# Hybrid layer: bidirectional state scan, gated channel mixing, feed-forward, modulated normalization

A Trainium2 kernel in Tile, and a series of changes to it. Each change is traced through the code, then its result is given.

The kernel treats 1152 tokens as nine chunks of 128 or three slices of 384, with channels on the partitions, and forms most large products from fp32 operands split into a high and a low F32R part, three matmuls per pair. A first phase computes the modulation vectors, the first norm and the mixing values; a second streams the input projection through convolutions into a per-group scan with forward and backward states; later phases do the output projection and a blocked feed-forward. Generators in `work`, advanced by `tick` between matmuls, interleave side jobs with the main stream, and `wait_for` keys in `done` hold a job's code back until another job's code has been written. Tiles come from tagged pools with fixed slot counts, and semaphores follow from the recorded accesses. PSUM is at first divided into four `acc` banks, two `tp` banks, one `S` bank and one `y` bank.

## The inputs

The reference program's inputs, by name, type and shape:

~~~text
x_prompt: float32 [1, 128, 1024]
x_sample: float32 [1, 1024, 1024]
state_ssd: float32 [1, 1, 2, 16, 64, 128]
c: float32 [1, 1024]
c_ctx: float32 [1024]
w_ada: float32 [1, 1024, 6144]
b_ada: float32 [1, 6144]
norm1_g: float32 [1, 1024]
w_in: float32 [1, 1024, 5152]
conv_w: float32 [1, 5, 2048]
conv_b: float32 [1, 2048]
dt_bias: float32 [1, 2, 16]
A_log: float32 [1, 2, 16]
d_skip: float32 [1, 16]
ssd_norm_g: float32 [1, 1024]
cm_ln_g: float32 [1, 1024]
cm_ln_b: float32 [1, 1024]
cm_w_s: float32 [1, 8, 128, 128]
cm_b_s: float32 [1, 8, 128]
w_out: float32 [1, 2048, 1024]
norm2_g: float32 [1, 1024]
w_ff1: float32 [1, 1024, 4096]
w_ff2: float32 [1, 4096, 1024]
final_norm_g: float32 [1024]
~~~

## The kernel

This version passes the check below. Parts that the changes do not touch are left out, as marked.

~~~python
from contextlib import ExitStack
import concourse.bass as bass
import concourse.tile as tile
from concourse import mybir
from concourse.masks import make_identity
from concourse._compat import with_exitstack
F32 = mybir.dt.float32
F32R = mybir.dt.float32r
AF = mybir.ActivationFunctionType
ALU = mybir.AluOpType
AX = mybir.AxisListType
P = 128
D = 1024
KD = 8
TP = 128
TS = 1024
T = TP + TS
NT = T // P
SL = 384
NS = T // SL
NH = 16
EPS = 1e-6
DFF = 4096
NV = 352
FB = 2
NEG = -1.0e9
_COLS = [("b_ada", 48), ("norm1_g", 8), ("norm2_g", 8), ("ssd_norm_g", 8), ("final_norm_g", 8), ("conv_b", 16),
         ("cm_ln_g", 8), ("cm_ln_b", 8), ("c", 8), ("c_ctx", 8), ("d_skip", 8), ("conv_w", 80)]
NCOL = sum(n for _, n in _COLS)
N_PM = 4
LAG_CONV = 4
Y_WEIGH = 3
Y_ST1 = 1
Y_ST2 = 2
Y_FWD = 1
Y_CHUNK = 2
Y_ADA = 3
AT_ADA = 27
AT_ROW = 8
FIRST = 7
LAG_MIX = 8
LAG_DECAY = 8
AT_N = (9, 14)
M_W2 = 4
AT_C = (1, 4)
AHEAD = 1
LO_DVE = "z"
MATS_AT = (0, 4, 8)
U_AT = (0, 2, 5, 7, 8)
TB = 288
NQ = T // (2 * TB)
NB = DFF // P // 4 - 1
SLOT = ((0, 3), (1, 2))
BANK = {6: 0, 1: 1, 2: 1, 5: 2, 3: 2, 7: 3, 4: 3}
W_OF = {1: 6, 2: 0, 4: 1, 5: 2, 6: 3, 7: 4, 3: 5}
H_OF = {1: 0, 2: 1, 3: 2, 5: 3, 6: 4, 7: 5, 4: 6}
RAW = ((0,1), (1,0), (0, 1))
W0 = (((0, 2),), ((2, 3), (3, 4)), ((4, 6),), ((6, 8),))
KG = ((0, 3), (3, 6), (6, 8))
def cut(c0, c1):
    if c0 < TP < c1:
        return [(c0, TP, 0), (TP, c1, 1)]
    return [(c0, c1, int(c0 >= TP))]
def parts(s):
    return cut(s * SL, (s + 1) * SL)
def scols(s):
    return slice(s * SL, (s + 1) * SL)
def cc(c):
    return slice(c * P + 4, c * P + 4 + P) if c else slice(0, P)
@with_exitstack
def hybrid_layer(ctx, tc, i, y_out, st_out):
    nc = tc.nc
    PS = bass.MemoryType.PSUM
    PE = mybir.EngineType.PE
    cst = ctx.enter_context(tc.tile_pool(name="cst", bufs=1))
    dr = ctx.enter_context(tc.tile_pool(name="dr", bufs=1, space=bass.MemoryType.DRAM))
    held = ExitStack()
    wp = held.enter_context(tc.tile_pool(name="wp", bufs=2, reuse_waits="tile"))
    hp = held.enter_context(tc.tile_pool(name="hp", bufs=6, reuse_waits="tile"))
    pm = held.enter_context(tc.tile_pool(name="pm", bufs=N_PM, space=PS, reuse_waits="tile"))
    pq = held.enter_context(tc.tile_pool(name="pq", bufs=1, space=PS, reuse_waits="tile"))
    stack = ExitStack()
    pools = {}
    def phase(side="left", **sizes):
        nonlocal stack
        stack.close()
        stack = ExitStack()
        for nm in list(pools):
            if nm not in ("x1", "sq", "hid1"):
                del pools[nm]
        for nm, n in sizes.items():
            pools[nm] = stack.enter_context(tc.tile_pool(name=nm, bufs=n, side=side, reuse_waits="tile"))
    def tl(tag, name, shape, dtype=F32):
        return pools[tag].tile([P] + list(shape), dtype, tag=tag, name=name)
    def big(name, shape, dtype=F32):
        return tl("b", name, shape, dtype)
    def med(name, shape=(SL,)):
        return tl("m", name, shape)
    def hpair(name):
        return tuple(hp.tile([P, KD, SL], F32R, tag="h", name=f"{name}{x}") for x in "hl")
    def mps(name="acc", w=SL):
        return pm.tile([P, 512], F32, tag="acc", name=name)[:, :w]
    def bank(tag, name, shape):
        return pq.tile([P] + list(shape), F32, tag=tag, name=name, bufs={"tp": 2, "S": 1, "y": 5 - N_PM}[tag])
    xT_d = dr.tile([NS, P, KD, SL], F32, name="xT_d")
    mix_d = dr.tile([P, KD, T], F32, name="mix_d")
    xc_d = [dr.tile([P, T], F32, name=f"xc_d{k}") for k in range(KD)]
    y_d = [dr.tile([P, 2, T], F32, name=f"y_d{g}") for g in range(4)]
    yz_d = [dr.tile([P, T], F32, name=f"yz_d{k}") for k in range(KD)]
    ycm_d = [dr.tile([P, T], F32, name=f"ycm_d{k}") for k in range(KD)]
    sq_d = dr.tile([P, T], F32, name="sq_d")
    arow_d = dr.tile([NT, 32, P], F32, name="arow_d")
    x1_d = dr.tile([P, KD, T], F32, name="x1_d")
    hid_d = [dr.tile([NQ, 7, P, 2, 2, TB], F32, name=f"hid_d{n}") for n in range(NB)]
    end_d = [[dr.tile([P, 2, 2, TB], F32, name=f"end_d{t}{n}") for n in range(2)] for t in range(2 * NQ)]
    vec = cst.tile([P, NCOL], F32, name="vec")
    nc.sync.dma_start(vec, i["vec"])
    eps_t = cst.tile([P, 1], F32, name="eps_t")
    nc.vector.memset(eps_t, EPS)
    ones = cst.tile([P, P], F32, name="ones")
    nc.vector.memset(ones, 1.0)
    ident = cst.tile([P, P], F32, name="ident")
# ... lines 123 to 128 left out
    def vcols(nm):
        return vec[:, off[nm][0]:off[nm][0] + off[nm][1]]
    def vcol(nm, k):
        return vec[:, off[nm][0] + k:off[nm][0] + k + 1]
    modT = cst.tile([P, 48, 2], F32, name="modT")
    gain1 = cst.tile([P, KD, 2], F32, name="gain1")
    gain2 = cst.tile([P, KD, 2], F32, name="gain2")
    g_half = cst.tile([P, KD], F32, name="g_half")
    dtr, lcol, wst, atot = (cst.tile([P, NT, 32], F32, name=nm) for nm in ("dtr", "lcol", "wst", "atot"))
    def split(hi, lo, src, lo_eng):
        nc.scalar.copy(hi, src)
        lo_eng.tensor_tensor(out=lo, in0=src, in1=hi.bitcast(F32), op=ALU.subtract)
    def wtile(src, name, tag="w", lo_eng=None):
        if tag == "w":
            raw = wp.tile([P, KD, P], F32, tag="raw", name=name + "r", bufs=2)
            hi, lo = (wp.tile([P, KD, P], F32R, tag="w", name=name + x, bufs=4) for x in "hl")
        else:
            raw = tl(tag + "r", name + "r", (KD, P))
            hi, lo = (tl(tag, name + x, (KD, P), F32R) for x in "hl")
        nc.sync.dma_start(raw, src)
        split(hi, lo, raw, lo_eng or nc.gpsimd)
        return hi, lo
    def product(ps, w, act, beside=None):
        wh, wl = w
        ah, al = act
        n = 0
        for k in range(KD):
            for a, b in ((wh, ah), (wh, al), (wl, ah)):
                nc.tensor.matmul(ps, a[:, k, :], b[:, k, :], start=n == 0, stop=n == 3 * KD - 1)
                n += 1
                if beside and n % KD == 0:
                    beside()
    def rms_factor(reds, name):
        w = reds[0].shape[-1]
        ps = mps(name + "p", w)
        for n, r in enumerate(reds):
            nc.tensor.matmul(ps, ones, r, start=n == 0, stop=n == len(reds) - 1)
        rs = med(name + "s", (w,))
        nc.scalar.activation(rs, ps, AF.Sqrt, bias=eps_t, scale=1.0 / D)
        nc.vector.reciprocal(rs, rs)
        return rs
    def modulate(xk, s, gain, sh0, hs, rs, ks=range(KD)):
        c0 = s * SL
        for a, b, v in parts(s):
            r = slice(a - c0, b - c0)
            for k in ks:
                o = med("hn")[:, :b - a]
                nc.vector.scalar_tensor_tensor(out=o, in0=xk[k][:, r], scalar=gain[:, k, v:v + 1], in1=rs[:, r],
                                               op0=ALU.mult, op1=ALU.mult)
                nc.scalar.activation(hs[0][:, k, r], o, AF.Identity, bias=modT[:, sh0 + k, v:v + 1])
                nc.vector.scalar_tensor_tensor(out=hs[1][:, k, r], in0=o, scalar=modT[:, sh0 + k, v:v + 1],
                                               in1=hs[0][:, k, r].bitcast(F32), op0=ALU.add, op1=ALU.subtract)
    phase("right", b=14, vg=4, m=4, xm=2, wa=2, ws=2, tab=1, cond=1, am=1)
    tab = tl("tab", "tab", (320,))
    nc.sync.dma_start(tab, i["sincos"])
    cw = cst.tile([P, 80], F32, name="cw")
    nc.vector.tensor_scalar(out=cw, in0=vcols("conv_w"), scalar1=0.5, scalar2=None, op0=ALU.mult)
    cbh = cst.tile([P, 16], F32, name="cbh")
    nc.vector.tensor_scalar(out=cbh, in0=vcols("conv_b"), scalar1=0.5, scalar2=None, op0=ALU.mult)
    nc.vector.tensor_scalar(out=g_half, in0=vcols("ssd_norm_g"), scalar1=0.5, scalar2=None, op0=ALU.mult)
    cv = tl("cond", "cond", (KD, 32))
    nc.vector.memset(cv, 0.0)
    for v, nm in ((0, "c_ctx"), (1, "c")):
        th = cst.tile([P, KD], F32, name=f"th{v}")
        nc.scalar.activation(th, vcols(nm), AF.Tanh, scale=0.5)
        nc.vector.scalar_tensor_tensor(out=th, in0=th, scalar=1.0, in1=vcols(nm), op0=ALU.add, op1=ALU.mult)
        nc.vector.tensor_scalar(out=cv[:, :, v], in0=th, scalar1=0.5, scalar2=None, op0=ALU.mult)
    loaded = {}
    def first_ada(q):
        ps = bank("y", "adaps", (256,))
        for n in range(KD // 2):
            wa = big("wa", (2, 2, 256))
            loaded[q] = nc.sync.dma_start(wa, i["w_ada1"][q, n]).ins
            for e in range(2):
                for j in range(2):
                    c = 2 * j + e
                    nc.tensor.matmul(ps[32 * c:32 * c + 32, :], cv[:, 2 * n + e, :], wa[:, e, j, :], start=n == 0,
                                     stop=n == KD // 2 - 1, tile_position=(0, 32 * c), skip_group_check=True)
            if n < KD // 2 - 1:
                yield
        am = tl("am", "am", (256,))
        nc.scalar.copy(am, ps)
        tq = bank("tp", "tq", (2, P))
        for k in range(2):
            nc.tensor.transpose(tq[:, k, :], am[:, k * P:(k + 1) * P], ident)
        tq = tq.rearrange("p k (j e v) -> p e j k v", j=2, e=2)
        ks = slice(2 * q, 2 * q + 2)
        o = modT[:, 0:16, :].rearrange("p (j k) v -> p j k v", j=2)[:, :, ks, :]
        b = vcols("b_ada")[:, 0:16].rearrange("p (j k) -> p j k", j=2)[:, :, ks].unsqueeze(3).to_broadcast([P, 2, 2, 2])
        nc.vector.tensor_tensor(out=o, in0=tq[:, 0, :, :, 0:2], in1=b, op=ALU.add)
        nc.vector.tensor_tensor(out=o, in0=tq[:, 1, :, :, 0:2], in1=o, op=ALU.add)
        nc.vector.scalar_tensor_tensor(out=gain1[:, ks, :], in0=o[:, 1], scalar=1.0,
                                       in1=vcols("norm1_g")[:, ks].unsqueeze(2).to_broadcast([P, 2, 2]), op0=ALU.add, op1=ALU.mult)
        yield
    def ada(r):
        ps = bank("S", "adaps", (512,))
        for k in range(KD):
            for j2 in range(2):
                wa = tl("wa", "wa", (D,)) if j2 else wp.tile([P, D], F32, tag="raw", name="wa", bufs=2)
                with tc.issue_after(latest):
                    nc.sync.dma_start(wa, i["w_ada"][2 * r - 2 + j2, k])
                for e in range(2):
                    j = 2 * j2 + e
                    nc.tensor.matmul(ps[32 * j:32 * j + 32, :], cv[:, k, :], wa[:, e * 512:(e + 1) * 512],
                                     start=k == 0, stop=k == KD - 1, tile_position=(0, 32 * j), skip_group_check=True)
            yield Y_ADA
        am = wp.tile([P, 512], F32, tag="raw", name="am", bufs=2)
        nc.vector.tensor_copy(am[:, 0:256], ps[:, 0:256])
        nc.scalar.copy(am[:, 256:512], ps[:, 256:512])
        tq = bank("tp", "tq", (4, P))
# ... lines 239 to 246 left out
    def mkgain(g, sc0, nm):
        for v in range(2):
            nc.vector.scalar_tensor_tensor(out=g[:, :, v], in0=modT[:, sc0:sc0 + 8, v], scalar=1.0,
                                           in1=vcols(nm), op0=ALU.add, op1=ALU.mult)
# ... lines 251 to 261 left out
    def square(x, acc):
        sq = med("sq")
        nc.scalar.activation(sq, x, AF.Square)
        if acc is not None:
            nc.vector.tensor_tensor(out=sq, in0=sq, in1=acc, op=ALU.add)
        return sq
    def first_norm(s):
        acc = None
        if s < 2:
            x = hp.tile([P, KD, SL], F32, tag="h", name=f"x{s}")
# ... lines 272 to 293 left out
    def wv_tiles(n):
        for a, b in KG:
            if n == 0 and a < 6:
                wv.append([wp.tile([P, 3, NV], F32R, tag="w", name="wv" + x, bufs=4) for x in "hl"])
            else:
                wv.append([big("wv" + x, (3, NV), F32R) for x in "hl"])
    def load_wv(n, pieces, eng=nc.gpsimd):
        for a, b in pieces:
            wh, wl = wv[3 * n + a // 3]
            r = slice(a % 3, a % 3 + b - a)
            raw = tl("wa", "vraw", (3, NV)) if RAW[n][a % len(RAW[n])] else wp.tile([P, 3, NV], F32, tag="raw", name="vraw", bufs=2)
            raw = raw[:, :b - a, :]
            d = nc.sync.dma_start(raw, i["w_v"][n, :, a:b, :])
            split(wh[:, r, :], wl[:, r, :], raw, eng)
        return d.ins
# ... lines 309 to 313 left out
    def spawn(gen, delay, kind=0):
        work.append([clock[0] + delay, gen, kind])
    def tick():
        clock[0] += 1
        for kind in (0, 1, 2):
            for w in sorted((w for w in work if w[2] == kind), key=lambda w: w[0]):
                if w[0] > clock[0]:
                    break
                d = next(w[1], 0)
                if d == 0:
                    work.remove(w)
                    break
                w[0] = clock[0] + abs(d)
                if d > 0:
                    break
    def wait_for(key):
        while key not in done:
            yield -1
# ... lines 332 to 343 left out
    row = cst.tile([P, 64 + NH], F32, name="row")
# ... lines 345 to 370 left out
    def row_sums():
        for q in range(2):
            ps = bank("tp", "rps", (4, P))
            nc.tensor.matmul(ps, ones, wsT[:, 4 * q:4 * q + 4, :], start=True, stop=True)
            for j in range(4):
                k = 4 * q + j
                nc.vector.scalar_tensor_tensor(out=bsb[:, k, :], in0=ps[:, j, :], scalar=vcol("cm_ln_b", k),
                                               in1=bsb[:, k, :], op0=ALU.mult, op1=ALU.add)
            yield 3
    def x_stores():
        for s, x in ((0, xk), (1, x1[0])):
            for k in range(KD):
                nc.sync.dma_start(xT_d[s, :, k, :], x[k])
    def next_norm(s, xk, acc):
        rs = rms_factor([acc], "n")
        modulate(xk, s, gain1, 0, h[s], rs)
        yield 1
    def later_ada():
        yield from ada(1)
        yield from ada(2)
        mkgain(gain2, 32, "norm2_g")
    def mix(s, vgs):
        mv = wp.tile([P, 3, 2], F32, tag="mv", name="mv")
        for j in range(3):
            st6 = wp.tile([P, 2, 6], F32, tag="st6", name="st6")
# ... lines 396 to 398 left out
        rstd = wp.tile([P, 3], F32, tag="rstd", name="rstd")
# ... lines 400 to 419 left out
    def decay_rates():
# ... lines 421 to 445 left out
        def dirs(t, d):
            return t.rearrange("p c (g d e) -> p (c g) d e", d=2, e=4)[:, :, d, :]
# ... lines 448 to 454 left out
        dec = med("dec")[:, :NT * 32].rearrange("p (c h) -> p c h", h=32)
        nc.vector.tensor_tensor(out=dec, in0=ps, in1=dtr, op=ALU.subtract)
        nc.scalar.activation(dec, dec, AF.Exp)
        nc.vector.tensor_tensor(out=wst, in0=dec, in1=wst, op=ALU.mult)
        nc.scalar.activation(atot, ps, AF.Exp)
        nc.vector.tensor_tensor(out=lcol, in0=lcol, in1=dtr, op=ALU.subtract)
        yield 2
        for c0 in range(0, NT, 3):
            ps = bank("tp", "arp", (3, P))
            for c in range(3):
                nc.tensor.transpose(ps[:32, c, :], dtr[:, c0 + c, :], ident)
            arw = med("arw", (3, P))
            nc.vector.tensor_copy(arw[:32], ps[:32])
            nc.sync.dma_start(arow_d[c0:c0 + 3].rearrange("c h t -> h c t"), arw[:32])
            yield 2
    stream = []
# ... lines 471 to 476 left out
    for s in range(NS):
        vgs = [tl("vg", "vg", (D,)) for _ in range(3)]
        if s + 1 < NS:
            if s:
                h.append(hpair(f"h{s + 1}"))
            with tc.issue_after(latest):
                spawn(next_norm(s + 1, *(first_norm(s + 1) if s else x1)), AT_N[s])
# ... lines 484 to 486 left out
        for n in range(3):
            early = s == 0 and n < 2
            for js in ((0, 1, 2),) if early else ((0,), (1,), (2,)):
                pss = early_ps[n] if early else [mps("vps")]
                for k in [k for m, k in todo if m == n] if early else range(KD):
                    v_products(n, k, js, pss, s)
                for j, ps in zip(js, pss):
# ... lines 494 to 497 left out
                    else:
                        nc.scalar.activation(vgs[j][:, n * NV - 32:(n + 1) * NV - 32], ps[:, 0:NV], AF.Gelu_apprx_tanh)
            if s == NS - 1 and n == 0:
                spawn(decay_rates(), 0)
        spawn(mix(s, vgs), 0)
    wn = wtile(i["w_in"][stream[0][2]], "wi")
    first = []
    for s in range(NS):
        first.append(mps("ips"))
        product(first[s], wn, h[s], tick)
    while work:
        tick()
    phase("right", xtm=1, mask=1, st=6, M=3, xw=1, xs=6, hf=2, yo=2, cb=1, H=2, B=2, cv=4, xp=2, m=2)
    mask = tl("mask", "mask", (2, P))
    nc.gpsimd.memset(mask, 0.0)
    for d, sg in ((0, 1), (1, -1)):
        nc.gpsimd.affine_select(out=mask[:, d, :], in_=mask[:, d, :], pattern=[[sg, P]], base=0, channel_multiplier=-sg,
                                compare_op=ALU.is_ge, fill=NEG)
    class Group:
        xtm = None
        n_x = 0
    def conv(kind, g, m, xp):
        acc = tl("cv", "cv", (1156,))
        nc.scalar.activation(acc, xp[:, 0:1156], AF.Identity, bias=cbh[:, m:m + 1], scale=cw[:, m:m + 1])
        yield 1
        for k in range(1, 5):
            nc.vector.scalar_tensor_tensor(out=acc, in0=xp[:, k:k + 1156], scalar=cw[:, 16 * k + m:16 * k + m + 1],
                                           in1=acc, op0=ALU.mult, op1=ALU.add)
            yield 1
        nc.scalar.activation(xp[:, 0:1156], acc, AF.Tanh)
        nc.vector.scalar_tensor_tensor(out=acc, in0=xp[:, 0:1156], scalar=1.0, in1=acc, op0=ALU.add, op1=ALU.mult)
        G = groups[g]
        if kind == "B":
            G.BT = acc
            spawn(b_tail(G, g), LAG_CONV)
        elif kind == "C":
            G.CT = acc
            spawn(c_tail(G, g), LAG_CONV)
        else:
# ... lines 537 to 541 left out
    def totm(src, put, gap):
        for c0 in range(0, NT, 4):
            n = min(4, NT - c0)
            ps = bank("tp", "tmp", (4, P))
            for c in range(n):
                nc.tensor.transpose(ps[:, c, :], src[:, cc(c0 + c)], ident)
            put(c0, c0 + n, ps[:, :n, :])
            yield gap
    def b_tail(G, g):
        if g:
            yield from wait_for(("states", g - 1))
        G.Bh, G.Bl = (tl("B", "B" + x, (NT, P), F32R) for x in "hl")
        def put(a, b, ps):
            nc.scalar.copy(G.Bh[:, a:b, :], ps)
            nc.vector.tensor_tensor(out=G.Bl[:, a:b, :], in0=ps, in1=G.Bh[:, a:b, :].bitcast(F32), op=ALU.subtract)
        yield from totm(G.BT, put, 1)
    def c_tail(G, g):
        if g:
            yield from wait_for(("scan", g - 1))
        G.cb = tl("cb", "cb", (NT, P))
        for c0 in range(0, NT, 4):
            n = min(4, NT - c0)
            ps = bank("tp", "cbp", (4, P))
            for c in range(n):
                nc.tensor.matmul(ps[:, c, :], G.BT[:, cc(c0 + c)], G.CT[:, cc(c0 + c)], start=True, stop=True)
            nc.scalar.copy(G.cb[:, c0:c0 + n, :], ps[:, :n, :])
            yield 1
    def x_tail(G, g, e, src):
        if g:
            yield from wait_for(("scan", g - 1))
        if G.xtm is None:
            G.xtm = tl("xtm", "xtm", (NT, 256))
        def put(a, b, ps):
            nc.scalar.copy(G.xtm[:, a:b, e * P:(e + 1) * P], ps)
        yield from totm(src, put, 1)
        G.n_x += 1
        if G.n_x == 2:
            done.add(("x", g))
    def heads(t):
        return t.rearrange("p (h q) -> p h q", q=64)
    def scan(g, G):
        def wcol(t, c, d):
            a = 8 * g + 4 * d
            return t[:, c, a:a + 4].unsqueeze(2).to_broadcast([P, 4, 64])
        yield from wait_for(("x", g))
        Ht = [tl("H", "H", (4, 256)) for _ in range(2)]
        Hb = [Ht[c // 4][:, c % 4, :] for c in range(8)]
        Hf = tl("hf", "Hf", (256,))
        nc.sync.dma_start(Hf, i["state"][g, :, 0, :])
        nc.sync.dma_start(Hb[7], i["state"][g, :, 1, :])
        def weigh(c, d):
            xw = tl("xw", "xw", (256,))
            nc.vector.tensor_tensor(out=heads(xw), in0=heads(G.xtm[:, c, :]), in1=wcol(wst, c, d), op=ALU.mult)
            xh, xl = (tl("xs", "xw" + x, (256,), F32R) for x in "hl")
            split(xh, xl, xw, nc.vector)
            return xh, xl
        def state(c, w, ps):
            xh, xl = w
            for n, (a, b) in enumerate(((G.Bh, xh), (G.Bh, xl), (G.Bl, xh))):
                nc.tensor.matmul(ps, a[:, c, :], b, start=n == 0, stop=n == 2)
        def decay(d, c, a, b):
            nc.gpsimd.tensor_tensor(out=heads(b), in0=heads(a), in1=wcol(atot, c, d), op=ALU.mult)
        def mats(c):
            ap = tl("st", "ap", (8, P))
            nc.sync.dma_start(ap, arow_d[c, 8 * g:8 * g + 8, :].partition_broadcast(P))
            ea = None
            if c:
                ea = tl("st", "ea", (8, P))
                nc.scalar.activation(ea, ap, AF.Exp)
                nc.gpsimd.tensor_tensor(out=ea, in0=ea, in1=G.CT[:, cc(c)].unsqueeze(1).to_broadcast([P, 8, P]), op=ALU.mult)
            nc.vector.tensor_tensor(out=ap.rearrange("p (d e) i -> p d e i", d=2), in0=ap.rearrange("p (d e) i -> p d e i", d=2),
                                    in1=mask.unsqueeze(2).to_broadcast([P, 2, 4, P]), op=ALU.add)
            for e in range(8):
                nc.scalar.activation(ap[:, e, :], ap[:, e, :], AF.Exp, bias=lcol[:, c, 8 * g + e:8 * g + e + 1])
            M = tl("M", "M", (4, P))
            nc.vector.tensor_tensor(out=M, in0=ap[:, 0:4], in1=ap[:, 4:8], op=ALU.add)
            nc.gpsimd.tensor_tensor(out=M, in0=M, in1=G.cb[:, c, :].unsqueeze(1).to_broadcast([P, 4, P]), op=ALU.mult)
            return M, ea
        todo = [(0, 0), (0, 1)] + [(c, 1) for c in range(8, 1, -1)]
        todo += [(c, 0) for c in range(1, 8)]
        ws = [weigh(*todo[n]) for n in range(AHEAD)]
        def weighed(n):
            if n + AHEAD < len(todo):
                ws.append(weigh(*todo[n + AHEAD]))
            return ws[n]
        decay(1, 8, Hb[7], Hb[6])
        yield Y_WEIGH
        ps = None
        nxt = []
        for n, (c, d) in enumerate(todo[:9]):
            if n % 2 == 0:
                ps = bank("S", "Sps", (2, 256))
            state(c, weighed(n), ps[:, n % 2, :])
            if n == 1:
                so = tl("st", "so", (2, 256))
                nc.vector.tensor_copy(so, ps)
                nc.sync.dma_start(st_out[g], so)
            elif n > 1:
                nc.vector.tensor_tensor(out=Hb[c - 2], in0=Hb[c - 2], in1=ps[:, n % 2, :], op=ALU.add)
                if c > 2:
                    decay(1, c - 1, Hb[c - 2], Hb[c - 3])
            if n in MATS_AT:
                nxt.append(mats(len(nxt)))
            yield Y_ST1 if n % 2 == 0 else Y_ST2
        yield 2
        Hn = tl("hf", "Hf", (256,))
        decay(0, 1, Hf, Hn)
        for c in range(NT):
            M, ea = nxt.pop(0)
            if 0 < c < 8:
                ps = bank("S", "Sps", (2, 256))
                state(c, weighed(8 + c), ps[:, 0, :])
                nc.vector.tensor_tensor(out=Hn, in0=Hn, in1=ps[:, 0, :], op=ALU.add)
                if c == 7:
                    done.add(("states", g))
                yield Y_FWD
            if c + len(MATS_AT) < NT:
                nxt.append(mats(c + len(MATS_AT)))
            yp = bank("y", "yp", (2, P))
            for e in range(2):
                ops = []
                for j in range(2):
                    hd = 2 * e + j
                    hc = slice(hd * 64, hd * 64 + 64)
                    o = [(G.xtm[:, c, hc], M[:, hd, :])]
                    if c:
                        o += [(Hb[c - 1][:, hc], ea[:, 4 + hd, :]), (Hf[:, hc], ea[:, hd, :])]
                    ops.append(o)
                n = len(ops[0])
                for q in range(n):
                    for j in range(2):
                        a, b = ops[j][q]
                        nc.tensor.matmul(yp[64 * j:64 * j + 64, e, :], a, b, start=q == 0, stop=q == n - 1,
                                         tile_position=(0, 64 * j), skip_group_check=True)
            yt = tl("yo", "yt", (2, P))
            nc.scalar.copy(yt, yp)
            nc.sync.dma_start(y_d[g][:, :, c * P:(c + 1) * P], yt)
            if 0 < c < 8:
                Hf = Hn
                if c < 7:
                    Hn = tl("hf", "Hf", (256,))
                    decay(0, c + 1, Hf, Hn)
            yield Y_CHUNK
        done.add(("scan", g))
    groups = [Group() for _ in range(4)]
    sqa = None
    for n, (kind, g, m) in enumerate(stream):
        w = wn
        if n + 1 < len(stream):
            wn = wtile(i["w_in"][stream[n + 1][2]], "wi", lo_eng=nc.vector if kind in LO_DVE else nc.gpsimd)
        if kind in "BCx":
            xp = tl("xp", "xp", (1160,))
            nc.gpsimd.memset(xp[:, 0:2], 0.0)
            nc.gpsimd.memset(xp[:, 130:134], 0.0)
            nc.gpsimd.memset(xp[:, 1158:1160], 0.0)
        elif kind == "u":
            mxt = tl("xp", "mxt", (T,))
            nc.sync.dma_start(mxt, mix_d[:, g, :])
        else:
            while ("scan", max(g // 2, 2)) not in done:
                tick()
            yt = tl("xp", "yt", (T,))
            nc.sync.dma_start(yt, y_d[g // 2][:, g % 2, :])
            xt = tl("cv", "xt", (T,))
            nc.sync.dma_start(xt, xc_d[g])
            nc.vector.scalar_tensor_tensor(out=yt, in0=xt, scalar=vcol("d_skip", g), in1=yt, op0=ALU.mult, op1=ALU.add)
            if sqa is None:
                sqa = tl("cv", "sqa", (T,))
        for s in range(NS):
            cs = scols(s)
# ... lines 712 to 716 left out
            if kind in "BCx":
                for a, b, v in parts(s):
                    o = a + 2 if v == 0 else a + 6
                    nc.scalar.copy(xp[:, o:o + b - a], ps[:, a - s * SL:b - s * SL])
            elif kind == "u":
                gu = med("gu")
                nc.scalar.activation(gu, ps, AF.Gelu_apprx_tanh)
                nc.vector.tensor_tensor(out=mxt[:, cs], in0=mxt[:, cs], in1=gu, op=ALU.mult)
            else:
                th = med("th")
                nc.scalar.activation(th, ps, AF.Tanh, scale=0.5)
                nc.vector.scalar_tensor_tensor(out=th, in0=th, scalar=1.0, in1=ps, op0=ALU.add, op1=ALU.mult)
                nc.vector.tensor_tensor(out=yt[:, cs], in0=yt[:, cs], in1=th, op=ALU.mult)
                sq = sqa[:, cs] if g == 0 else med("sq4")
                nc.scalar.activation(sq, yt[:, cs], AF.Square)
                if g:
                    nc.gpsimd.tensor_tensor(out=sqa[:, cs], in0=sqa[:, cs], in1=sq, op=ALU.add)
# ... lines 734 to 743 left out
    pools["sq"] = held.enter_context(tc.tile_pool(name="sq", bufs=2, reuse_waits="tile"))
    pools["x1"] = ctx.enter_context(tc.tile_pool(name="x1", bufs=KD, side="right", reuse_waits="tile"))
# ... lines 746 to 749 left out
    def add_scaled(ps, m, cols, g0):
        for a, b, v in cut(cols.start, cols.stop):
            nc.vector.scalar_tensor_tensor(out=x1[m][:, a:b], in0=ps[:, a - cols.start:b - cols.start],
                                           scalar=modT[:, g0 + m, v:v + 1], in1=x1[m][:, a:b], op0=ALU.mult, op1=ALU.add)
    def out_product(half, m, slices, acts, w):
        for s in slices:
            ps = mps("ops")
            product(ps, w, acts[s])
            add_scaled(ps, m, scols(s), 16)
            if half == 0:
                sumsq(s, xs1[s][m])
    def cm_acts(s, pair):
        ah, al = pair
        for k in range(KD):
            ld = med("ld")
            nc.sync.dma_start(ld, ycm_d[k][:, scols(s)])
            split(ah[:, k, :], al[:, k, :], ld, nc.vector)
        return pair
    def ssd_acts(s, pair):
        ah, al = pair
        for k in range(KD):
            ld = med("ld")
            nc.sync.dma_start(ld, yz_d[k][:, scols(s)])
            nc.gpsimd.tensor_tensor(out=ld, in0=ld, in1=rs_y[:, scols(s)], op=ALU.mult)
            nc.scalar.activation(ah[:, k, :], ld, AF.Copy, scale=g_half[:, k:k + 1])
            nc.vector.scalar_tensor_tensor(out=al[:, k, :], in0=ld, scalar=g_half[:, k:k + 1], in1=ah[:, k, :].bitcast(F32),
                                           op0=ALU.mult, op1=ALU.subtract)
        return pair
    def a0pair(name):
        return tuple(tl("a0", name + x, (KD, SL), F32R) for x in "hl")
# ... lines 780 to 797 left out
    def sumsq(key, x, eng=nc.vector):
        if key not in sums:
            sums[key] = tl("sq", "red", (x.shape[-1],))
            nc.scalar.activation(sums[key], x, AF.Square)
        else:
            sq = med("sq", (x.shape[-1],))
            nc.scalar.activation(sq, x, AF.Square)
            eng.tensor_tensor(out=sums[key], in0=sums[key], in1=sq, op=ALU.add)
    h2 = []
    def norm2(s):
        rs = rms_factor([sums[s]], "n")
        h2.append(hpair(f"h2{s}"))
        modulate(xs1[s], s, gain2, 24, h2[s], rs)
        for k in range(KD):
            nc.sync.dma_start(x1_d[:, k, scols(s)], x1[k][:, scols(s)])
# ... lines 813 to 820 left out
    pools["r"] = first.enter_context(tc.tile_pool(name="r", bufs=4, side="right", reuse_waits="tile"))
    def ff1(f, put, w=None, slices=range(NS)):
        w = w or wtile(i["w_ff1"][f], "w1")
        for s in slices:
            ps = mps("fps")
            product(ps, w, h2[s])
            put(s, ps)
    def to_blocks(e, R):
        def put(s, ps):
            for t in range(2 * NQ):
                a, b = max(t * TB, s * SL), min((t + 1) * TB, (s + 1) * SL)
                if a < b:
                    nc.scalar.activation(R[t // 2][:, SLOT[e][t % 2], a - t * TB:b - t * TB], ps[:, a - s * SL:b - s * SL], AF.Relu)
        return put
    def combine(R, n, q):
        b11, b21, b22, t1, t2, t3, t4 = (R[:, j, :] for j in range(7))
        nc.scalar.activation(R[:, 0:4, :], R[:, 0:4, :], AF.Square)
        for o, x, y, op in ((t3, b22, t1, ALU.subtract), (t1, t1, b11, ALU.subtract), (t2, t3, b11, ALU.add), (t4, b21, t2, ALU.subtract)):
            nc.gpsimd.tensor_tensor(out=o, in0=x, in1=y, op=op)
        rh = tl("rh", "rh", (7, TB), F32R)
        split(rh, R.bitcast(F32R), R, nc.vector)
        for z, x in enumerate((rh.bitcast(F32), R)):
            nc.sync.dma_start(hid_d[n // 2][q, :, :, n % 2, z, :].rearrange("j p t -> p j t"), x)
    ring = iter(["x1"] * 8 + ["hid1"] * 7 + ["hid2"] * 3 + (["x1"] * 8 + ["hid1"] * 7 + ["hid2"] * 3) * 8)
    def ringed(name, shape, dtype=F32R):
        return tl(next(ring), name, shape, dtype)
    def w2_load(kb, m, place):
        for e in range(2):
            for f, o in ((0, 6), (1, 0)):
                nc.sync.dma_start(place[e][:, o:o + 2, :], i["w_ff2"][4 * kb + 2 * e + f][:, 2 * m:2 * m + 2, :])
    def w2_combine(F):
        a12, a22, s1, s2, s3, s4, a11, a21 = (F[..., j, :] for j in range(8))
        for o, x, y, op in ((s3, a11, a21, ALU.subtract), (s1, a21, a22, ALU.add), (s2, s1, a11, ALU.subtract), (s4, a12, s2, ALU.subtract)):
            nc.gpsimd.tensor_tensor(out=o, in0=x, in1=y, op=op)
    def hidden(kb, q, js):
        out = {}
        for j in js:
            out[j] = ringed("hid", (2, 2, TB))
            nc.sync.dma_start(out[j].bitcast(F32), hid_d[kb][q, H_OF[j]])
        return out
    SOLE, MORE = (1, 7, 5, 6), (2, 4, 3)
    ORDER = [(js, q) for js in (SOLE, MORE) for q in range(NQ)]
    def first_operands():
        F = [ringed("wf", (8, P), F32) for e in range(2)]
# ... lines 865 to 877 left out
    for n in range(2 * NB):
        R = [tl("r", "r", (7, TB)) for _ in range(NQ)]
# ... lines 880 to 894 left out
    pools["hid1"] = ctx.enter_context(tc.tile_pool(name="hid1", bufs=7, side="right", reuse_waits="tile"))
# ... lines 896 to 916 left out
    pf = banks.enter_context(tc.tile_pool(name="pf", bufs=2, space=PS, reuse_waits="tile"))
    phase(wf1=1, wr1=2, x=1, fin=6, hid2=3, wf0=1, wr0=2, acc=8)
    acc = [[tl("acc", "acc", (7, TB)) for _ in range(NQ)] for _ in range(4)]
    def w2_blocks(kb, m):
        F = tl(f"wf{m % 2}", "wf", (2, 8, P))
        w2_load(kb, m, (F[:, 0], F[:, 1]))
        w2_combine(F)
        wh, wl = (tl(f"wr{m % 2}", "w2" + x, (2, 7, P), F32R) for x in "hl")
        for e in range(2):
            split(wh[:, e], wl[:, e], F[:, e, 0:7, :], nc.vector)
        return [[wh[:, 0], wh[:, 1]], [wl[:, 0], wl[:, 1]]]
    def products(ps, js, w, h, first):
        for j in js:
            n = 0
            for e in range(2):
                for wz, hz in ((0, 0), (0, 1), (1, 0)):
                    nc.tensor.matmul(ps[:, BANK[j], :TB], w[wz][e][:, W_OF[j], :], h[j][:, e, hz, :], start=first and n == 0, stop=n == 5,
                                     skip_group_check=True)
                    n += 1
    def evict(o, ps, fresh):
        if fresh:
            return nc.scalar.copy(o, ps).ins
        return nc.vector.tensor_tensor(out=o, in0=o, in1=ps, op=ALU.add).ins
    def slot(m, t):
        return acc[m // 2][t // 2][:, ((4, 5), (6, 3))[m % 2][t % 2], :]
    def assemble(m, q):
        A = acc[m][q]
# ... lines 944 to 963 left out
    def put_together(behind):
        if todo:
            todo.pop(0).send(behind)
    units = [(kb, m) for kb in range(NB) for m in range(4)]
    w_next = w_first
    for n, (kb, m) in enumerate(units):
# ... lines 970 to 976 left out
        pss = [pf.tile([P, 4, 512], F32, tag="u", name="ups") for _ in range(NQ)]
# ... lines 978 to 987 left out
    pl = ctx.enter_context(tc.tile_pool(name="pl", bufs=6, space=PS, reuse_waits="tile"))
    pn = ctx.enter_context(tc.tile_pool(name="pn", bufs=2, space=PS, reuse_waits="tile"))
    ws, fs = [], [[None, None] for t in range(2 * NQ)]
    def f_load(t, n):
        fs[t][n] = ringed("f", (2, 2, TB))
        nc.sync.dma_start(fs[t][n].bitcast(F32), end_d[t][n])
    for n in range(4):
        raw = tl(f"wf{n % 2}", "wl", (KD, P))
        nc.sync.dma_start(raw, i["w_ff2"][4 * NB + n])
        ws.append([ringed("w" + x, (KD, P)) for x in "hl"])
        split(*ws[n], raw, nc.vector)
        if n % 2:
            f_load(0, n // 2)
# ... lines 1001 to 1004 left out
    def final(t, c0, c1, reds):
        cols = slice(c0, c1)
        ps = pn.tile([P, 512], F32, tag="n", name="nps")[:, :c1 - c0]
        for n, r in enumerate(reds):
            nc.tensor.matmul(ps, ones, r[:, cols], start=n == 0, stop=n == len(reds) - 1)
        rs = tl("fin", "rs", (c1 - c0,))
        nc.scalar.activation(rs, ps, AF.Sqrt, bias=eps_t, scale=1.0 / D)
        nc.vector.reciprocal(rs, rs)
        for m in range(KD):
            x = slot(m, t)[:, cols]
            if m not in early:
                nc.vector.scalar_tensor_tensor(out=x, in0=x, scalar=vcol("final_norm_g", m), in1=rs, op0=ALU.mult, op1=ALU.mult)
            else:
                nc.gpsimd.tensor_tensor(out=x, in0=x, in1=rs, op=ALU.mult)
            (nc.scalar if t == 2 * NQ - 1 and m % 2 else nc.sync).dma_start(y_out[m, :, t * TB + c0:t * TB + c1], x)
    behind = None
    for t in range(2 * NQ):
        red = tl("fin", "red", (TB,))
        for m in range(KD):
            ps = pl.tile([P, 512], F32, tag="l", name="lps")[:, :TB]
            k = 0
            for n, (wh, wl) in enumerate(ws):
                for a, z in ((wh, 0), (wh, 1), (wl, 0)):
                    nc.tensor.matmul(ps, a[:, m, :], fs[t][n // 2][:, n % 2, z, :], start=k == 0, stop=k == 11)
                    k += 1
            o = slot(m, t)
            for a, b, v in cut(t * TB, (t + 1) * TB):
                r = slice(a - t * TB, b - t * TB)
                last = nc.vector.scalar_tensor_tensor(out=o[:, r], in0=ps[:, r], scalar=modT[:, 40 + m, v:v + 1], in1=o[:, r],
                                                      op0=ALU.mult, op1=ALU.add).ins
            sq = red if m == 0 else tl("fin", "sq", (TB,))
            nc.scalar.activation(sq, o, AF.Square)
            if 0 < m < KD - 1 or (m and t < 2 * NQ - 1):
                nc.gpsimd.tensor_tensor(out=red, in0=red, in1=sq, op=ALU.add)
            if m in early:
                nc.scalar.activation(o, o, AF.Copy, scale=vcol("final_norm_g", m))
            if t == 0 and m == 0:
                put_together(last)
            if t < 2 and m in (1, 5):
                g = assemble(2 * t + m // 4, 1)
                next(g)
                todo.append(g)
            if t < 2 and m in (3, 7):
                put_together(last)
            if m == 2 and t:
                final(t - 1, 0, TB, [behind])
        behind = red
    for c in range(0, TB, TB // 2):
        final(2 * NQ - 1, c, c + TB // 2, [red, sq])
    stack.close()
def _positions():
    import numpy as np
    nf = D // 4
    omega = (np.float32(1.0) / (np.float32(10000.0) ** (np.arange(nf, dtype=np.float32) / np.float32(nf)))).astype(np.float32)
    ar = np.arange(16, dtype=np.float32)[:, None] * omega
    ac = np.arange(64, dtype=np.float32)[:, None] * omega
    a = np.concatenate([np.sin(ar), np.cos(ar)], 1).astype(np.float32).T.reshape(4, P, 16)
    b = np.concatenate([np.sin(ac), np.cos(ac)], 1).astype(np.float32).T.reshape(4, P, 64)
    return np.concatenate([a.transpose(1, 0, 2).reshape(P, 64), b.transpose(1, 0, 2).reshape(P, 256)], 1)
def _layout(x):
    import numpy as np
    def fcol(a):
        return a.reshape(-1, P).T
    def wcols(w, cols):
        w = w[:, cols].reshape(KD, P, -1, P)
        return w.transpose(2, 1, 0, 3)
    def gde(a):
        return a.reshape(a.shape[:-1] + (2, 4, 4)).swapaxes(-3, -2).reshape(a.shape)
    w = {k: v[0] for k, v in x.items() if k not in ("c_ctx", "final_norm_g")}
    tok = np.concatenate([x["x_prompt"][0], x["x_sample"][0]], 0)
# ... lines 1075 to 1079 left out
    return {
# ... lines 1081 to 1089 left out
        "w_in": wcols(win, order),
        "w_out": np.stack([wcols(w["w_out"][:D], slice(None)), wcols(w["w_out"][D:], slice(None))]),
        "w_ff1": wcols(w["w_ff1"], slice(None)),
        "w_ff2": w["w_ff2"].reshape(DFF // P, P, KD, P),
        "sincos": _positions(),
    }
_OUTS = [("y", (KD, P, T)), ("state", (4, P, 512))]
def kernel(**inputs):
# ... lines 1098 to 1104 left out
    for name, a in _layout({k: _np.asarray(v) for k, v in inputs.items()}).items():
        a = _np.ascontiguousarray(a)
        arrays[f"in_{name}_dram"] = a
        args[name] = nc.dram_tensor(f"in_{name}_dram", a.shape, _mybir.dt.from_np(a.dtype), kind="ExternalInput").ap()
    outs = [nc.dram_tensor(f"out_{nm}_dram", shape, F32, kind="ExternalOutput").ap() for nm, shape in _OUTS]
# ... lines 1110 to 1117 left out
~~~

## The check

Each version is built for the chip and then run in the instruction-level simulator with its race detector on. The run must end, and the outputs must be finite and agree with the reference within bounds. A version can fail by a data race (a PSUM bank conflict among them), a semaphore race, a deadlock, NaN or inf, wrong values, a read of memory that it has not written, or a refusal by the build. The simulator fills memory that was never written with NaN and refuses most reads of bytes that still belong to an earlier tile. Tile gives a tile its slot at its first write; tiles of one tag take their slots in the order in which the code first writes them, while other ready work may be reordered; a deadlock over slots is found when the kernel is built.

## Change 1, to the kernel above

~~~diff
--- before.py
+++ after.py
@@ -178,7 +178,7 @@
                 nc.scalar.activation(hs[0][:, k, r], o, AF.Identity, bias=modT[:, sh0 + k, v:v + 1])
                 nc.vector.scalar_tensor_tensor(out=hs[1][:, k, r], in0=o, scalar=modT[:, sh0 + k, v:v + 1],
                                                in1=hs[0][:, k, r].bitcast(F32), op0=ALU.add, op1=ALU.subtract)
-    phase("right", b=14, vg=4, m=4, xm=2, wa=2, ws=2, tab=1, cond=1, am=1)
+    phase(b=14, vg=4, m=4, xm=2, wa=2, ws=2, tab=1, cond=1, am=1)
     tab = tl("tab", "tab", (320,))
     nc.sync.dma_start(tab, i["sincos"])
     cw = cst.tile([P, 80], F32, name="cw")
@@ -507,7 +507,7 @@
         product(first[s], wn, h[s], tick)
     while work:
         tick()
-    phase("right", xtm=1, mask=1, st=6, M=3, xw=1, xs=6, hf=2, yo=2, cb=1, H=2, B=2, cv=4, xp=2, m=2)
+    phase("right", xtm=1, mask=1, st=4, M=3, ea=4, xs=6, hf=2, yo=2, cb=1, H=2, B=2, cv=4, xp=2, m=2)
     mask = tl("mask", "mask", (2, P))
     nc.gpsimd.memset(mask, 0.0)
     for d, sg in ((0, 1), (1, -1)):
@@ -590,10 +590,12 @@
         nc.sync.dma_start(Hf, i["state"][g, :, 0, :])
         nc.sync.dma_start(Hb[7], i["state"][g, :, 1, :])
         def weigh(c, d):
-            xw = tl("xw", "xw", (256,))
-            nc.vector.tensor_tensor(out=heads(xw), in0=heads(G.xtm[:, c, :]), in1=wcol(wst, c, d), op=ALU.mult)
             xh, xl = (tl("xs", "xw" + x, (256,), F32R) for x in "hl")
-            split(xh, xl, xw, nc.vector)
+            for e in range(4):
+                q, x = slice(64 * e, 64 * e + 64), 8 * g + 4 * d + e
+                nc.scalar.activation(xh[:, q], G.xtm[:, c, q], AF.Copy, scale=wst[:, c, x:x + 1])
+                nc.vector.scalar_tensor_tensor(out=xl[:, q], in0=G.xtm[:, c, q], scalar=wst[:, c, x:x + 1], in1=xh[:, q].bitcast(F32),
+                                               op0=ALU.mult, op1=ALU.subtract)
             return xh, xl
         def state(c, w, ps):
             xh, xl = w
@@ -606,9 +608,10 @@
             nc.sync.dma_start(ap, arow_d[c, 8 * g:8 * g + 8, :].partition_broadcast(P))
             ea = None
             if c:
-                ea = tl("st", "ea", (8, P))
-                nc.scalar.activation(ea, ap, AF.Exp)
-                nc.gpsimd.tensor_tensor(out=ea, in0=ea, in1=G.CT[:, cc(c)].unsqueeze(1).to_broadcast([P, 8, P]), op=ALU.mult)
+                ea = tl("ea", "ea", (4, P))
+                for j in range(2):
+                    nc.sync.dma_start(ea[64 * j:64 * j + 64], arow_d[c, 8 * g + j:8 * g + 8:2, :].partition_broadcast(64))
+                nc.scalar.activation(ea, ea, AF.Exp)
             nc.vector.tensor_tensor(out=ap.rearrange("p (d e) i -> p d e i", d=2), in0=ap.rearrange("p (d e) i -> p d e i", d=2),
                                     in1=mask.unsqueeze(2).to_broadcast([P, 2, 4, P]), op=ALU.add)
             for e in range(8):
@@ -659,22 +662,21 @@
                 nxt.append(mats(c + len(MATS_AT)))
             yp = bank("y", "yp", (2, P))
             for e in range(2):
-                ops = []
                 for j in range(2):
                     hd = 2 * e + j
-                    hc = slice(hd * 64, hd * 64 + 64)
-                    o = [(G.xtm[:, c, hc], M[:, hd, :])]
-                    if c:
-                        o += [(Hb[c - 1][:, hc], ea[:, 4 + hd, :]), (Hf[:, hc], ea[:, hd, :])]
-                    ops.append(o)
-                n = len(ops[0])
-                for q in range(n):
-                    for j in range(2):
-                        a, b = ops[j][q]
-                        nc.tensor.matmul(yp[64 * j:64 * j + 64, e, :], a, b, start=q == 0, stop=q == n - 1,
-                                         tile_position=(0, 64 * j), skip_group_check=True)
+                    nc.tensor.matmul(yp[64 * j:64 * j + 64, e, :], G.xtm[:, c, hd * 64:hd * 64 + 64], M[:, hd, :], start=True, stop=True,
+                                     tile_position=(0, 64 * j), skip_group_check=True)
             yt = tl("yo", "yt", (2, P))
             nc.scalar.copy(yt, yp)
+            if c:
+                yq = bank("tp", "yq", (2, 2, P))
+                for d, H in ((1, Hb[c - 1]), (0, Hf)):
+                    for e in range(2):
+                        nc.tensor.matmul(yq[:, d, e, :], H[:, e * P:(e + 1) * P], G.CT[:, cc(c)], start=True, stop=True)
+                ed = ea.rearrange("p (d e) i -> p d e i", d=2)
+                nc.vector.tensor_tensor(out=ed, in0=yq, in1=ed, op=ALU.mult)
+                for d in (1, 0):
+                    nc.gpsimd.tensor_tensor(out=yt, in0=yt, in1=ed[:, d], op=ALU.add)
             nc.sync.dma_start(y_d[g][:, :, c * P:(c + 1) * P], yt)
             if 0 < c < 8:
                 Hf = Hn
@@ -1046,7 +1048,7 @@
                 todo.append(g)
             if t < 2 and m in (3, 7):
                 put_together(last)
-            if m == 2 and t:
+            if m == 4 and t:
                 final(t - 1, 0, TB, [behind])
         behind = red
     for c in range(0, TB, TB // 2):
~~~

The change moves the first phase's pools to the default side, splits weighted x per head without xw, applies ea after the state products in yq, resizes pools, and runs final later. Two things are to be checked: whether tiles of cv, tp, st and ea get slots without a cycle while scan reads G.CT through its last chunk, and whether yq, ea and yt agree on head, direction and partition.

`cv` has four slots, and `G.CT` keeps one until the `yq` matmuls of chunk 8; `scan` writes no `cv` tile. In `tp`, two banks, the next group's `c_tail` and `x_tail` stand behind `wait_for(("scan", g - 1))`, so only its `b_tail` can come between two `yq`. Its transposes read `G.BT`, and its copies fill the `B` slots that the `state` call of chunk 7, written before `("states", g)` is added, frees. `c_tail` reads `G.BT` too, in group 0 with no wait, so B precedes C and is at most its group's third `cv` tile, beside the old `G.CT`. `mats` runs three chunks ahead: `ea` holds chunks c to c+3 in four slots, and `st` serves only `ap` and `so`. No wait leads back. `st=4` and `ea=4` take the 24576 bytes per partition that `st=6` took, and `xw` is gone.

The DMAs put row `8 * g + j` + 2t in partitions 64j to 64j+63; t = 2d + e is head 2e + j, direction d. `yq[:, d, e, :]` holds column 128e + 64j + q of `H` at partition 64j + q, the same head, as does `yp`. The exponential does not vary along the contracted axis, so it may multiply afterwards. `yq` fills one 2048-byte bank with four single matmuls; the Trainium skill's PSUM page says a start clears bits, not data.

Verdict: it passes the check.

Result: the version passed the check.

## Change 2, on top of change 1

~~~diff
--- before.py
+++ after.py
@@ -178,7 +178,7 @@
                 nc.scalar.activation(hs[0][:, k, r], o, AF.Identity, bias=modT[:, sh0 + k, v:v + 1])
                 nc.vector.scalar_tensor_tensor(out=hs[1][:, k, r], in0=o, scalar=modT[:, sh0 + k, v:v + 1],
                                                in1=hs[0][:, k, r].bitcast(F32), op0=ALU.add, op1=ALU.subtract)
-    phase(b=14, vg=4, m=4, xm=2, wa=2, ws=2, tab=1, cond=1, am=1)
+    phase("right", b=14, vg=4, m=4, xm=2, wa=2, ws=2, tab=1, cond=1, am=1)
     tab = tl("tab", "tab", (320,))
     nc.sync.dma_start(tab, i["sincos"])
     cw = cst.tile([P, 80], F32, name="cw")
~~~

The change opens the first phase's pools on the right side, where the second phase's pools also go. Two things are to be checked: whether every second-phase tile is first written only after the last access to the first-phase bytes it covers, with no circular wait through first or wn, and whether the first phase's right-side pools fit beside cst, wp and hp.

Both `phase` calls now stack from the right, so second-phase tiles, `xtm` first, lie on bytes that the first phase's pools used. `while work:` drains every generator before the second call, and `phase` runs `stack.close()` before opening pools. Each first-phase access therefore precedes each second-phase write in the code, and the tracked dependency makes the write wait.

A circle would need a first-phase access waiting on the second phase. `wn` takes two of four `w` slots, but its readers, the three calls `product(first[s], wn, h[s], tick)`, precede the boundary. `first` holds three `acc` slots across it. `N_PM` is 4, so one slot remains; a first-phase sum placed there is read by first-phase instructions, which free it. The chain from `xp` ends there.

The call keeps `b=14, vg=4, m=4, xm=2, wa=2, ws=2, tab=1, cond=1, am=1`, so the bytes beside `cst`, `wp` and `hp` are the same sum. The other right-side pools, `x1`, `r` and `hid1` among them, open later, and the second phase's open after `stack.close()`. They fit.

Verdict: it passes the check.

Result: the version passed the check.

## Change 3, to the kernel above

~~~diff
--- before.py
+++ after.py
@@ -507,7 +507,7 @@
         product(first[s], wn, h[s], tick)
     while work:
         tick()
-    phase("right", xtm=1, mask=1, st=6, M=3, xw=1, xs=6, hf=2, yo=2, cb=1, H=2, B=2, cv=4, xp=2, m=2)
+    phase("right", xtm=1, mask=1, st=4, M=3, ea=4, xs=6, hf=2, yo=2, cb=1, H=2, B=2, cv=4, xp=2, m=2)
     mask = tl("mask", "mask", (2, P))
     nc.gpsimd.memset(mask, 0.0)
     for d, sg in ((0, 1), (1, -1)):
@@ -590,10 +590,12 @@
         nc.sync.dma_start(Hf, i["state"][g, :, 0, :])
         nc.sync.dma_start(Hb[7], i["state"][g, :, 1, :])
         def weigh(c, d):
-            xw = tl("xw", "xw", (256,))
-            nc.vector.tensor_tensor(out=heads(xw), in0=heads(G.xtm[:, c, :]), in1=wcol(wst, c, d), op=ALU.mult)
             xh, xl = (tl("xs", "xw" + x, (256,), F32R) for x in "hl")
-            split(xh, xl, xw, nc.vector)
+            for e in range(4):
+                q, x = slice(64 * e, 64 * e + 64), 8 * g + 4 * d + e
+                nc.scalar.activation(xh[:, q], G.xtm[:, c, q], AF.Copy, scale=wst[:, c, x:x + 1])
+                nc.vector.scalar_tensor_tensor(out=xl[:, q], in0=G.xtm[:, c, q], scalar=wst[:, c, x:x + 1], in1=xh[:, q].bitcast(F32),
+                                               op0=ALU.mult, op1=ALU.subtract)
             return xh, xl
         def state(c, w, ps):
             xh, xl = w
@@ -1046,7 +1048,7 @@
                 todo.append(g)
             if t < 2 and m in (3, 7):
                 put_together(last)
-            if m == 2 and t:
+            if m == 4 and t:
                 final(t - 1, 0, TB, [behind])
         behind = red
     for c in range(0, TB, TB // 2):
~~~

The change computes weigh's split per head without xw, cuts st to four slots, adds a pool named ea, and runs final at m == 4. Two things are to be checked: whether four st slots suffice for ap, ea and so with mats running three chunks ahead, and whether weigh fills all of xh and xl using the wst column of each head and direction.

`ap` and `ea` share tag `st`; `so` uses it once, at `n == 1`. `MATS_AT` prepares chunks 0 to 2, and the loop calls `mats(c + len(MATS_AT))` before chunk c's `yp`. From c = 1, `ea` of c, c+1 and c+2 fill three slots, `ap` of c+3 takes the fourth, and `ea` of c+3 waits for chunk c's matmuls. These need `M` and `ea` of c, `G.xtm`, `Hb[c - 1]` and `Hf`, all written earlier in the code, and the `y` bank that `nc.scalar.copy(yt, yp)` of c-1 empties. No `yield` stands between, and none of these needs the waiting tile. The same matmuls free `M` of c for c+3. Four slots suffice.

In `weigh`, e runs 0 to 3 over 64 columns each, so all 256 columns of `xh` and `xl` are written. Column `8 * g + 4 * d + e` is head e of the four that `wcol` starts at `8 * g + 4 * d`. With `AHEAD` 1, two pairs use four of six `xs` slots. Pool `ea` receives no tile. In `final`, `red` of t-1 and t hold two of six `fin` slots, and each `sq` frees its slot at the `nc.gpsimd` add into `red` of t, which does not wait for `final`, so `rs` gets one.

Verdict: it passes the check.

Result: the version passed the check.
